# A change to a kernel

A Trainium2 kernel in raw Bass. Each change is traced through the code before it is run; then its result is given, and at the end why.

## The inputs

From the reference program:

~~~python
D_MODEL = 2048
BATCH = 1
SEQ = 256
DEPTH = 1
CHUNK = 64
Q_BLOCK = 128
EPS = 1e-6
GDN_HEADS = 6
GDN_DK = 128
GDN_DV = 128
GDN_CONV = 4
GDN_QK_W = GDN_HEADS * GDN_DK
GDN_V_W = GDN_HEADS * GDN_DV
ML_HEADS = 4
ML_DK = 128
ML_DV = 128
ML_QK_W = ML_HEADS * ML_DK
ML_V_W = ML_HEADS * ML_DV
SB_HEADS = 6
SB_DH = 128
SB_W = SB_HEADS * SB_DH
MEM_LEN = 256
XA_HEADS = 4
XA_DH = D_MODEL // XA_HEADS
D_FF = 5632
FFN_CONV = 3
IN_SIZES = (2 * GDN_QK_W + GDN_V_W,
            GDN_HEADS,
            GDN_HEADS,
            GDN_V_W,
            ML_QK_W, ML_QK_W, ML_V_W,
            ML_HEADS, ML_HEADS,
            ML_V_W,
            SB_W, SB_W, SB_W,
            3 * D_MODEL)
IN_WIDTH = sum(IN_SIZES)
BR_W = GDN_V_W + ML_V_W + SB_W
kernel_name = 'hybrid_gdn_mlstm_stickbreak_streaming_encoder'
~~~

The reference program's inputs, by name, type and shape:

~~~text
x: float32 [1, 256, 2048]
mem: float32 [1, 256, 2048]
norm_mix: float32 [1, 2048]
w_in: float32 [1, 2048, 13588]
gdn_conv: float32 [1, 4, 2304]
gdn_a_log: float32 [1, 6]
gdn_dt_bias: float32 [1, 6]
gdn_norm: float32 [1, 128]
ml_gate_bias: float32 [1, 2, 4]
ml_norm: float32 [1, 128]
w_br: float32 [1, 2048, 2048]
w_out: float32 [1, 2048, 2048]
norm_xa: float32 [1, 2048]
norm_mem: float32 [1, 2048]
xa_wq: float32 [1, 2048, 2048]
xa_wkv: float32 [1, 2048, 4096]
xa_wo: float32 [1, 2048, 2048]
xa_qnorm: float32 [1, 512]
xa_knorm: float32 [1, 512]
norm_ffn: float32 [1, 2048]
ffn_up: float32 [1, 2048, 11264]
ffn_conv: float32 [1, 3, 11264]
ffn_down: float32 [1, 5632, 2048]
~~~

## The kernel

This version passes the check below. Parts that the changes do not touch are left out, as marked.

~~~python
import math
from contextlib import ExitStack
import numpy as np
import concourse.bass as bass
from concourse import mybir
P = 128
SEQ, D = 256, 2048
TT = SEQ // P
KC = D // P
GH, MH, SH = 6, 4, 6
DK = 128
XH = 4
# ... lines 13 to 16 left out
CW = 256
# ... lines 18 to 30 left out
FM, TM_, BR, DOWN = "feature-major", "token-major", "branches", "down"
# ... lines 32 to 35 left out
STREAM = [
    ("A", "w_in", C_A, 9, FM), ("Z", "w_in", C_Z, 3, FM), ("GA", "w_in", C_G, GA_UNITS, FM),
    ("BQK", "w_in", C_QKB, 4, FM), ("BV", "w_in", C_VB, 2, TM_), ("BO", "w_in", C_O, 2, FM),
    ("CQK", "w_in", C_QKC, 6, FM), ("CV", "w_in", C_VC, 3, TM_),
    ("GB", "w_in", C_G + GA_UNITS * CW, GB_UNITS, FM),
    ("GC", "w_in", C_G + (GA_UNITS + GB_UNITS) * CW, 3 * D // CW - GA_UNITS - GB_UNITS, FM),
    ("BR", "w_br", 0, 8, BR), ("WO", "w_out", 0, 8, FM),
    ("K", "xa_wkv", 0, 8, FM), ("Q", "xa_wq", 0, 8, FM), ("V", "xa_wkv", D, 8, TM_),
    ("XO", "xa_wo", 0, 8, FM), ("UP", "ffn_up", 0, 2 * FC // 2, FM), ("DN", "ffn_down", 0, 8 * NDG, DOWN),
]
FIRST, COUNT = {}, {}
_u = 0
for _n, _w, _c, _k, _kind in STREAM:
    FIRST[_n], COUNT[_n] = _u, _k
    _u += _k
# ... lines 51 to 56 stand in the diff
    return FIRST[name] + COUNT[name] - 1
def evacuated(name, i):
    engine, n = EVAC[name], 0
# ... lines 60 to 68 stand in the diff
    name = phase_of(u)
    return name, u - FIRST[name], u % 2, u // 2, half
def first_half(name, i=0):
    return 2 * (FIRST[name] + i)
def phase_of(u):
    for n, _, _, k, _ in STREAM:
        if FIRST[n] <= u < FIRST[n] + k:
            return n
    raise ValueError(u)
def shape_masks():
    r, c = np.arange(P)[:, None], np.arange(P)[None, :]
    ident = (r == c)
    levels = [((r >> (l + 1)) == (c >> (l + 1))) & ((r >> l) % 2 == 1) & ((c >> l) % 2 == 0) for l in range(7)]
    upper = r <= c
    later = r >= c
    t = np.arange(SEQ)[None, :]
    strict = np.concatenate([r < t, r < c], 1)
    incl = np.concatenate([r <= t, r <= c], 1)
    return np.concatenate([ident, upper, later] + levels + [np.where(strict, 0, -BIG), np.where(incl, 0, BIG)],
                          1).astype(np.float32)
def build_program(nc, T, out):
    f32, f32r = mybir.dt.float32, mybir.dt.float32r
    ALU, ACT, AX = mybir.AluOpType, mybir.ActivationFunctionType, mybir.AxisListType
    ctx = ExitStack()
    with ctx:
        def sb(name, shape, dt=f32, stack=ctx):
            return stack.enter_context(nc.sbuf_tensor(name, shape, dt))
# ... lines 96 to 103 stand in the diff
        e_scope.close()
        p_scope = ExitStack()
        prob = sb("prob", [P, TT, XH, SEQ], f32, p_scope)
        p_scope.close()
        x_home = sb("x_home", [P, 2 * KC * SEQ + 32], f32r)
        x_hl = x_home[:, 8:8 + 2 * KC * SEQ].rearrange("p (j k s) -> p j k s", j=2, k=KC)
        tmp = sb("tmp", [P, 2, 1024])
        ident = sb("ident", [P, P])
        upper = sb("upper", [P, P])
        later = sb("later", [P, P])
        ones = sb("ones", [P, P])
        rstd = sb("rstd", [P, SEQ])
        vec1 = sb("vec1", [P, 74])
        vec2 = sb("vec2", [P, GDN_TAPS, 18])
        vec3 = sb("vec3", [P, FFN_TAPS, 2 * FC])
        cols = sb("cols", [P, TT, P])
        colm = sb("colm", [P, TT, MH])
        small = sb("small", [P, 128])
        r_scope = ExitStack()
        xT = sb("xT", [P, KC, SEQ], f32, r_scope)
        yT = xT
        a_scope = ExitStack()
        A = lambda name, shape, dt=f32: sb(name, shape, dt, a_scope)
# ... lines 127 to 134 left out
        slab = sb("slab", [P, 5, 12, P], f32, s_scope)
        s_scope.close()
        w_scope = ExitStack()
        gw = sb("gw", [P, KC, 2 * GH + 2 * MH], f32, w_scope)
        gw_hi = sb("gw_hi", [P, KC, P], f32r, w_scope)
        gw_lo = sb("gw_lo", [P, KC, P], f32r, w_scope)
        vecs = sb("vecs", [P, 5, P], f32, w_scope)
# ... lines 142 to 144 left out
        gates = sb("gates", [P, 3 * KC, SEQ], f32, b_scope)
        y_hl = sb("y_hl", [P, 2, KC, SEQ], f32r, b_scope)
        b_scope.close()
        c_scope = ExitStack()
        mem_hl = sb("mem_hl", [P, 2, KC, SEQ], f32r, c_scope)
        kT = sb("kT", [P, KC, SEQ], f32, c_scope)
        v_tm = sb("v_tm", [P, TT, D], f32, c_scope)
        qT = sb("qT", [P, KC, SEQ], f32, c_scope)
# ... lines 153 to 155 left out
        act_hl = sb("act_hl", [P, 2, FC, SEQ], f32r, d_scope)
        minor = sb("minor", [P, 2, SEQ], f32, d_scope)
        d_scope.close()
        bank = [ctx.enter_context(nc.psum_tensor(f"bank{i}", [P, 512], f32)) for i in range(8)]
# ... lines 160 to 192 left out
        raw_full = [sem("raw_full0"), sem("raw_full1")]
        hi_ready = sem("hi_ready")
        lo_ready = sem("lo_ready")
        half_used = sem("half_used")
        act_evac, dve_evac = sem("act_evac"), sem("dve_evac")
        evac = {"act": act_evac, "dve": dve_evac}
# ... lines 199 to 226 left out
        sb_t, sb_zv, sb_a, sb_sp, sb_r, sb_x, sb_e, sb_o, sb_y = (sem("sb_" + n) for n in (
            "t", "zv", "a", "sp", "r", "x", "e", "o", "y"))
        y_hi, y_lo, br_c, br_m, m_hi, m_lo = (sem(n) for n in ("y_hi", "y_lo", "br_c", "br_m", "m_hi", "m_lo"))
        xk_s, xk_t, xk_v, xk_a, xq_s, xq_t, xq_v, xq_a = (sem(n) for n in (
            "xk_s", "xk_t", "xk_v", "xk_a", "xq_s", "xq_t", "xq_v", "xq_a"))
        xk_r, xq_r = sem("xk_r"), sem("xq_r")
        xl_t, xl_v, xl_a, xp_v, xp_t, xp_e, xo_t, xo_h, xo_l = (sem(n) for n in (
            "xl_t", "xl_v", "xl_a", "xp_v", "xp_t", "xp_e", "xo_t", "xo_h", "xo_l"))
        f_c, f_g, f_s, f_p, f_h, f_l = (sem("ffn_" + n) for n in ("c", "g", "s", "p", "h", "l"))
        f_minor, f_scaled = sem("ffn_minor"), sem("ffn_scaled")
        ot_t, ot_e = sem("ot_t"), sem("ot_e")
        block = ctx.enter_context(nc.Block())
        @block.sync
# ... lines 240 to 249 stand in the diff
                if name == "UP":
                    with sp.Fori(0, n // 2) as i:
                        for j in range(2):
                            par, h0 = slot_of(name, j)
                            load(par, i + h0, W[w][:, :, bass.ds(i * CW + j * FF, CW)], KC)
                    return
                if name == "DN":
                    with sp.Fori(0, n // NDG) as i:
# ... lines 258 to 263 stand in the diff
                    u = u0 + i
                    pairs = (n - i) // 2
                    if u % 2 == 0 and u >= 2 and pairs > 1:
                        with sp.Fori(0, pairs) as r:
                            for j in range(2):
                                load(j, r + u // 2, W[w][:, :, bass.ds(r * (2 * CW) + (c0 + (i + j) * CW), CW)], KC)
                        i += 2 * pairs
                    else:
                        load(u % 2, u // 2, W[w][:, :, c0 + i * CW:c0 + (i + 1) * CW], KC)
                        i += 1
            c = T["shape_masks"]
            x_cols = T["x"][0].rearrange("(a p) d -> p a d", p=P)
            for j in range(2):
                sp.dma_start(x_tm[:, :, j * (D // 2):(j + 1) * (D // 2)], x_cols[:, :, j * (D // 2):(j + 1) * (D // 2)]).then_inc(x_in[j], 16)
                if j == 0:
                    sp.dma_start(ident[:, :], c[:, 0:P]).then_inc(const_in, 16)
                    sp.dma_start(vecs[0:KC, 0, :], T["norm_mix"].rearrange("o (c p) -> (o c) p", p=P)).then_inc(mix_in, 16)
            first_w = W["w_in"][:, :, C_A:C_A + CW]
            raw_0 = raw[:, 0, :].rearrange("p (k n) -> p k n", n=CW)
            sp.dma_start(raw_0[:, 0:KC // 2, :], first_w[:, 0:KC // 2, :]).then_inc(w0_in, 16)
            sp.dma_start(raw_0[:, KC // 2:KC, :], first_w[:, KC // 2:KC, :]).then_inc(raw_full[0], 16)
            load(1, 0, W["w_in"][:, :, C_A + CW:C_A + 2 * CW], KC, first=True)
            row = KC
            for name, k in (("norm_xa", 16), ("norm_mem", 16), ("norm_ffn", 16), ("xa_qnorm", 4),
                            ("xa_knorm", 4), ("gdn_norm", 1), ("ml_norm", 1)):
                sp.dma_start(vecs[row:row + k, 0, :], T[name].rearrange("o (c p) -> (o c) p", p=P)).then_inc(vec_in, 16)
                row += k
            sp.dma_start(vecs[0:72, 1, :], T["gdn_conv"][0].rearrange("t (c p) -> (t c) p", p=P)).then_inc(vec_in, 16)
            sp.dma_start(vecs[0:2 * FC, 2:5, :], T["ffn_conv"][0].rearrange("t (c p) -> c t p", p=P)).then_inc(vec_in, 16)
            sp.dma_start(nalog, T["gdn_a_log"].rearrange("o h -> h o")).then_inc(vec_in, 16)
            sp.dma_start(dtb, T["gdn_dt_bias"].rearrange("o h -> h o")).then_inc(vec_in, 16)
            sp.dma_start(ib, T["ml_gate_bias"][0, 0:1, :].rearrange("o h -> h o")).then_inc(vec_in, 16)
            sp.dma_start(fb, T["ml_gate_bias"][0, 1:2, :].rearrange("o h -> h o")).then_inc(vec_in, 16)
            sp.dma_start(gw[:, :, 0:2 * GH], W["w_in"][:, :, C_AB:C_AB + 2 * GH]).then_inc(gw_in, 16)
            sp.dma_start(gw[:, :, 2 * GH:2 * GH + 2 * MH], W["w_in"][:, :, C_IF:C_IF + 2 * MH]).then_inc(gw_in, 16)
            sp.dma_start(upper[:, :], c[:, P:2 * P]).then_inc(causal_in, 16)
            sp.dma_start(later[:, :], c[:, 2 * P:3 * P]).then_inc(causal_in, 16)
            sp.dma_start(lev[:, :, :], c[:, 3 * P:10 * P].rearrange("p (l n) -> p l n", l=7)).then_inc(lev_in, 16)
            for name, _, _, _, _ in STREAM:
                stream(name)
        def halves(tile, kind, half, slot):
            if kind == TM_:
                return tile[:, slot, half * (KC // 2) * CW:(half + 1) * (KC // 2) * CW]
            k = DG if kind == DOWN else KC
            return tile[:, slot, 0:k * CW].rearrange("p (k n) -> p k n", n=CW)[:, :, half * P:(half + 1) * P]
        def split_out(tile, kind, half):
            if kind == TM_:
                return tile[:, half, :]
            k = DG if kind == DOWN else KC
            return tile[:, half, 0:k * P].rearrange("p (k n) -> p k n", n=P)
        @block.gpsimd
        def _(pool):
            pool.memset(gw_hi[:, :, :].bitcast(f32), 0.0).then_inc(gw_zero, 1)
            pool.memset(gw_lo[:, :, :].bitcast(f32), 0.0).then_inc(gw_zero, 1)
            pool.wait_ge(hi_ready, 5)
# ... lines 319 to 321 left out
            def store_gates(i):
                name, k = ("GA", i) if i < GA_UNITS else ("GB", i - GA_UNITS)
                pool.wait_ge(act_evac, evacuated(name, k)[1])
# ... lines 325 to 345 left out
            pool.wait_ge(dve_evac, evacuated("BR", 7)[1])
            pool.dma_start(mem_tm, T["mem"][0].rearrange("(a p) d -> p a d", p=P)).then_inc(mem_in, 16)
            pool.wait_ge(dve_evac, evacuated("XO", 7)[1])
# ... lines 349 to 353 left out
            for c in range(D // CW):
                pool.wait_ge(ot_e, c + 1)
                pool.dma_start(out[0].rearrange("(a p) d -> p a d", p=P)[:, :, c * CW:(c + 1) * CW],
                               o_tm[:, :, c * CW:(c + 1) * CW]).then_inc(stored, 16)
            pool.wait_ge(stored, 16 * (D // CW))
        def each_unit(eng, name, fn, start=0, stop=None):
            u0, n = FIRST[name], COUNT[name] if stop is None else stop
            i = start
            while i < n:
                u, pairs = u0 + i, (n - i) // 2
# ... lines 364 to 373 left out
        kind_of = {n: k for n, _, _, _, k in STREAM}
        def mb(i):
            return bank[4 + i % 4]
        def xb(n):
            return bank[1 + n % 7]
        GATES = ((0, 0, GH), (32, GH, GH), (64, 2 * GH, MH), (96, 2 * GH + MH, MH))
        def up_bank(par, half):
            return bank[4 + 2 * par + half]
        def mb6(i):
            return bank[2 + i % 6]
        @block.scalar
        def _(act):
            def copy(out_, in_, func=ACT.Copy, **kw):
                return nc.scalar.activation(out_, in_, func, **kw)
            def hi_half(name, i, par, hp, half):
# ... lines 389 to 395 stand in the diff
            def first(name):
                hi(name, 0, FIRST[name] % 2, FIRST[name] // 2)
            def beside(m):
                hi_half(*half_of(m + 1))
                name, i, par, hp, _ = half_of(m - 2 if m >= 2 else 0)
# ... lines 401 to 406 stand in the diff
                if name == "BV":
                    for a in range(TT):
                        last = copy(v_b[:, a, 2 * i:2 * i + 2, 0:DK],
                                    bank[par + 2 * a][:, :].rearrange("p (x h d) -> p x h d", x=2, h=2)[:, 0])
                elif name == "CV":
# ... lines 412 to 419 stand in the diff
                        act.wait_ge(row_v, ROW_V)
                    else:
                        act.wait_ge(g_out[k % 2], 16 * (k // 2))
                    last = copy(tmp[:, k % 2, 0:512], b[:, :], ACT.Sigmoid)
                elif name == "GC":
                    last = copy(gates[:, bass.ds(i * 2 + 2 * (GA_UNITS + GB_UNITS), 2), :].rearrange("p c s -> p (c s)"), b[:, :], ACT.Sigmoid)
                else:
                    to, func = {"A": (proj[:, 0:18, :], ACT.Copy), "Z": (zs, ACT.Silu), "BQK": (qk_b, ACT.Copy),
                                "BO": (o_b, ACT.Sigmoid), "CQK": (qk_c, ACT.Copy),
                                "K": (kT, ACT.Copy), "Q": (qT, ACT.Copy)}[name]
                    last = copy(strips(to), b[:, :], func)
                last.then_inc(act_evac, 1)
            def evac_last(name):
                u = last_unit(name)
                evac_unit(name, COUNT[name] - 1, u % 2, u // 2)
# ... lines 435 to 443 left out
            def squares(k, src, c):
# ... lines 445 to 449 left out
                copy(tmp[:, 1 if c else 0, :], src[:, 4 * c:4 * c + 4, :].rearrange("p c s -> p (c s)"), ACT.Square).then_inc(n_sq, 1)
# ... lines 451 to 458 left out
            def norm_beside(k, m, src, gain, dst):
                beside(m)
                if k == 1:
                    act.wait_ge(m_lo, COUNT["BR"])
                else:
                    act.wait_ge(n_lo, 4 * k - 4)
                    act.wait_ge(dve_evac, evacuated("WO", 7)[1])
                squares(k, src, 0)
                squares(k, src, 1)
                beside(m + 1)
                squares(k, src, 2)
                beside(m + 2)
                squares(k, src, 3)
# ... lines 472 to 493 left out
            def first_weights(j, done):
                act.wait_ge(*((raw_full[0], 16) if j else (w0_in, 16)))
                ks = slice(j * (KC // 2), (j + 1) * (KC // 2))
                copy(split_out(w_hi, FM, 0)[:, ks, :], halves(raw, FM, 0, 0)[:, ks, :]).then_inc(done, 1)
# ... lines 498 to 513 left out
            first_weights(1, hi_ready)
# ... lines 515 to 522 left out
            for at, c0, k in GATES:
                last = copy(gw_hi[:, :, at:at + k], gw[:, :, c0:c0 + k])
# ... lines 525 to 623 left out
            first("BV")
            evac_last("BQK")
            rest("BV")
            first("BO")
# ... lines 628 to 690 left out
            first("BR")
            evac_last("GC")
            def merged_hi(i, par):
                act.wait_ge(br_m, i + 1)
                copy(x_hl[:, 0, bass.ds(i * 2, 2), :].rearrange("p c s -> p (c s)"), tmp[:, par, 0:512]).then_inc(m_hi, 1)
            def br_unit(i, par, hp):
                hi_half("BR", i, par, hp, 0)
                if not isinstance(i, int) or i >= 2:
# ... lines 699 to 703 left out
            merged_hi(COUNT["BR"] - 2, 1 - last_unit("BR") % 2)
            hi_half(*half_of(first_half("WO") + 1))
            merged_hi(COUNT["BR"] - 1, last_unit("BR") % 2)
# ... lines 707 to 715 left out
            norm_beside(1, m + 2, memT, g_mem, mem_hl)
# ... lines 717 to 720 left out
            m = first_half("Q")
            hi_half(*half_of(m))
            for j in range(XH + 2):
                beside(m + 2 * j)
                if j == 0:
                    act.wait_ge(n_lo, 8)
                    act.wait_ge(act_evac, evacuated("K", 7)[1])
# ... lines 728 to 736 left out
            rest("Q", 7)
# ... lines 738 to 744 left out
            m = first_half("V")
            hi_half(*half_of(m))
            beside(m)
            act.wait_ge(act_evac, evacuated("Q", 7)[1])
# ... lines 749 to 754 left out
            beside(m + 2)
            act.wait_ge(xq_v, 1)
            copy(xss, xss, ACT.Sqrt).then_inc(xq_a, 1)
            nc.scalar.preload_act_table_set("natural_log_exp_and_others")
            for p in range(XH):
                beside(m + 3 + p)
                for a in range(TT):
                    j = 2 * p + a
                    act.wait_ge(xl_v, 2 * j + 2)
                    copy(prob[:, a, p, :], mb(j)[:, 0:SEQ], ACT.Exp, bias=xmx[:, j:j + 1], scale=xss[:, j:j + 1],
                         accum_out=xsum[:, j:j + 1]).then_inc(xl_a, 1)
            for p in range(2):
                beside(m + 7 + p)
# ... lines 768 to 774 stand in the diff
                    evac_last("V")
                    hi_half(*half_of(m + 17))
                for c in cs_:
                    output_hi(c)
            def new_residual(i, par):
                act.wait_ge(dve_evac, i + evacuated("XO", 0)[1])
                if not isinstance(i, int) or i >= 2:
                    act.wait_ge(x_add, i - 1)
                copy(tmp[:, par, 0:512], xT[:, bass.ds(i * 2, 2), :].rearrange("p c s -> p (c s)"), ACT.Square).then_inc(x_sq, 1)
                for x in range(2):
                    last = copy(xg[:, bass.ds(i * 2 + x, 1), :].rearrange("p c s -> p (c s)"),
                                xT[:, bass.ds(i * 2 + x, 1), :].rearrange("p c s -> p (c s)"), scale=g_ffn[:, bass.ds(i * 2 + x, 1)])
                last.then_inc(x_g, 1)
# ... lines 788 to 800 left out
            new_residual(COUNT["XO"] - 1, last_unit("XO") % 2)
# ... lines 802 to 809 left out
            def minor_part(j, up):
                par, h0 = slot_of("UP", up)
                act.wait_ge(half_used, j * 4 + (4 * h0 + 2 * par + 2))
                act.wait_ge(dve_evac, j * 2 + evacuated("UP", up)[1] - 1)
# ... lines 814 to 816 left out
            def product_hi(j):
                act.wait_ge(f_p, j + 1)
                copy(act_hl[:, 0, bass.ds(j * 2, 2), :].rearrange("p c s -> p (c s)"), tmp[:, 1, 512:1024]).then_inc(f_h, 1)
# ... lines 820 to 837 left out
            with act.Fori(1, D // CW) as c:
# ... lines 839 to 842 left out
                copy(o_tm[:, :, bass.ds((c - 1) * CW, CW)].rearrange("p a (x d) -> p a x d", x=2),
                     bank[6][:, :].rearrange("p (a x d) -> p a x d", a=TT, x=2)).then_inc(ot_e, 1)
            act.wait_ge(ot_t, D // CW)
            copy(o_tm[:, :, D - CW:D].rearrange("p a (x d) -> p a x d", x=2),
                 bank[6][:, :].rearrange("p (a x d) -> p a x d", a=TT, x=2)).then_inc(ot_e, 1)
        class Count:
            def __init__(self, eng, sem_):
                self.eng, self.sem, self.n = eng, sem_, 0
            def __call__(self, ins):
                ins.then_inc(self.sem, 1)
                self.n += 1
            def settle(self, back=0):
                self.eng.wait_ge(self.sem, self.n - back)
        @block.vector
        def _(dve):
            v = nc.vector
            tt = v.tensor_tensor
            bc = lambda t, shape: t.to_broadcast(shape)
# ... lines 861 to 868 stand in the diff
            def first(name):
                lo(name, 0, FIRST[name] % 2, FIRST[name] // 2)
            def add_residual(name, i, par, hp):
                dve.wait_ge(half_used, hp * 4 + (2 * par + 2))
                x2 = xT[:, bass.ds(i * 2, 2), :].rearrange("p c s -> p (c s)")
                tt(x2, bank[par][:, :], x2, ALU.add).then_inc(dve_evac, 1)
            def beside(m):
                lo_half(*half_of(m + 1))
                name, i, par, hp, _ = half_of(m - 2 if m >= 2 else 0)
                if m >= 2 and m % 2 == 0 and name in ("WO", "XO"):
                    add_residual(name, i, par, hp)
            def rest(name, start=1, stop=None):
                def unit(i, par, hp):
# ... lines 882 to 893 left out
            def normed(k, src, c):
                if c >= 2:
                    dve.wait_ge(n_lo, 4 * k + c - 5)
                tt(tmp[:, c % 2, :].rearrange("p (c s) -> p c s", c=4), src[:, 4 * c:4 * c + 4, :],
                   bc(rstd[:, :].unsqueeze(1), [P, 4, SEQ]), ALU.mult).then_inc(n_n, 1)
            def lower_part(k, gain, dst, c):
                dve.wait_ge(n_hi, 4 * k + c - 3)
                for j in range(4):
                    last = v.scalar_tensor_tensor(dst[:, 1, 4 * c + j, :], tmp[:, c % 2, j * SEQ:(j + 1) * SEQ],
                                                  gain[:, 4 * c + j:4 * c + j + 1], dst[:, 0, 4 * c + j, :].bitcast(f32),
                                                  ALU.mult, ALU.subtract)
# ... lines 905 to 913 left out
            def norm_beside(k, m, src, gain, dst):
# ... lines 915 to 924 left out
                normed(k, src, 0)
                normed(k, src, 1)
                beside(m + 5)
                lower_part(k, gain, dst, 0)
                normed(k, src, 2)
                beside(m + 6)
                lower_part(k, gain, dst, 1)
                normed(k, src, 3)
# ... lines 933 to 943 left out
            def first_lower(n):
                dve.wait_ge(xn_h, n + 1)
                for x in range(2):
                    last = v.scalar_tensor_tensor(x_hl[:, 1, 2 * n + x, :], xb(n)[:, x * SEQ:(x + 1) * SEQ],
                                                  g_mix[:, 2 * n + x:2 * n + x + 1], x_hl[:, 0, 2 * n + x, :].bitcast(f32),
                                                  ALU.mult, ALU.subtract)
                last.then_inc(xn_l, 1)
            def first_weights(j, ready, done):
                dve.wait_ge(ready, 1)
                ks = slice(j * (KC // 2), (j + 1) * (KC // 2))
                tt(split_out(w_lo, FM, 0)[:, ks, :], halves(raw, FM, 0, 0)[:, ks, :],
                   split_out(w_hi, FM, 0)[:, ks, :].bitcast(f32), ALU.subtract).then_inc(done, 1)
# ... lines 956 to 980 left out
            first_weights(1, hi_ready, lo_ready)
# ... lines 982 to 991 left out
            for at, c0, k in GATES:
                last = tt(gw_lo[:, :, at:at + k], gw[:, :, c0:c0 + k], gw_hi[:, :, at:at + k].bitcast(f32), ALU.subtract)
# ... lines 994 to 1011 left out
            rv(v.scalar_tensor_tensor(rl, rf, 0.0, t1, ALU.min, ALU.subtract))
# ... lines 1013 to 1023 left out
            rv(tt(ri, ri, t1, ALU.subtract))
# ... lines 1025 to 1030 left out
            for a in range(TT):
                sl = slice(a * P, a * P + P)
                rv(v.tensor_scalar(rt[64:64 + GH, sl], g_row[:, sl], g_row[:, a * P + P - 1:a * P + P], -1.0, ALU.subtract, ALU.mult))
# ... lines 1034 to 1037 left out
            def tap_of(j, d):
                tap = GDN_TAPS - 1 - d
                if d == 0:
                    dve.wait_ge(act_evac, evacuated("A", 3 * j + 2)[1])
# ... lines 1042 to 1106 left out
            for j in range(3):
                dve.wait_ge(dec_t, j + 1)
                for x in range(2):
                    for a in range(TT):
                        h = 2 * j + x
                        v.tensor_scalar(S_L[:, a * GH + h, :], mb6(j + 3)[:, x * SEQ + a * P:x * SEQ + a * P + P],
                                        cols[:, a, 32 + h:33 + h], 0.0, ALU.subtract, ALU.max).then_inc(dec_v, 1)
# ... lines 1114 to 1129 left out
            cc(tt(S_T, bc(ident[:, :].unsqueeze(1), bshape), S_C, ALU.subtract))
# ... lines 1131 to 1134 left out
            for l in range(7):
# ... lines 1136 to 1140 left out
                elif l == 1:
# ... lines 1142 to 1144 left out
                elif l == 2:
# ... lines 1146 to 1151 left out
                for g in range(3):
                    if l == 0:
                        tt(S_U[:, 4 * g:4 * g + 4, :], bc(ident[:, :].unsqueeze(1), [P, 4, P]),
                           bank[5 + g][:, :].rearrange("p (n s) -> p n s", n=4), ALU.subtract).then_inc(d_e, 1)
# ... lines 1156 to 1171 left out
            for j in range(3):
                dve.wait_ge(a_t, j + 1)
                for x in range(2):
                    for a in range(TT):
                        h = 2 * j + x
                        av(v.tensor_scalar(S_L[:, a * GH + h, :], bank[4 + j][:, x * SEQ + a * P:x * SEQ + a * P + P],
                                           cols[:, a, 32 + h:33 + h], 0.0, ALU.subtract, ALU.min))
# ... lines 1179 to 1207 left out
            dve.wait_ge(act_evac, evacuated("Z", 2)[1])
# ... lines 1209 to 1216 left out
            first("BV")
            rest("BV")
            first("BO")
            rest("BO")
            def ml_weights(h):
                b = bank[4 + 2 * ML_PAIR[h]], bank[5 + 2 * ML_PAIR[h]]
                dve.wait_ge(ml_s, h + 1)
                v.scalar_tensor_tensor(ml_x[:, h, 0:SEQ], b[0][:, 0:SEQ], cols[:, 0, 96 + h:97 + h], pos_mask[:, 0:SEQ],
                                       ALU.subtract, ALU.add).then_inc(ml_v, 1)
                v.scalar_tensor_tensor(ml_x[:, h, SEQ:384], b[0][:, P:SEQ], cols[:, 1, 96 + h:97 + h], pos_mask[:, SEQ:384],
                                       ALU.subtract, ALU.add).then_inc(ml_v, 1)
# ... lines 1228 to 1287 left out
            for h in range(SH):
                dve.wait_ge(sb_r, h + 1)
                tt(sb_z[:, h, :], sb_z[:, h, :], mb6(h + 2)[:, 0:384], ALU.subtract).then_inc(sb_x, 1)
            for j in range(4, 9):
                beside(m + j)
            for c in range(4):
                beside(first_half("GC") + 1 + c)
                dve.wait_ge(y_hi, c + 1)
                tt(y_hl[:, 1, 4 * c:4 * c + 4, :], yT[:, 4 * c:4 * c + 4, :], y_hl[:, 0, 4 * c:4 * c + 4, :].bitcast(f32),
                   ALU.subtract).then_inc(y_lo, 1)
            rest("GC", 3)
            first("BR")
            dve.wait_ge(act_evac, evacuated("GC", COUNT["GC"] - 1)[1])
            dve.wait_ge(g_back, 16 * G_PIECES)
            def merge(i, par, hp):
                dve.wait_ge(half_used, hp * 4 + (2 * par + 2))
                if not isinstance(i, int) or i >= 2:
                    dve.wait_ge(m_lo, i - 1)
                m0, m1 = tmp[:, par, 0:512], tmp[:, par, 512:1024]
                gate = lambda j: gates[:, bass.ds(i * 2 + j * KC, 2), :].rearrange("p c s -> p (c s)")
# ... lines 1308 to 1315 left out
            def merged_lo(i, par):
                dve.wait_ge(m_hi, i + 1)
                two = lambda j: x_hl[:, j, bass.ds(i * 2, 2), :].rearrange("p c s -> p (c s)")
                tt(two(1), tmp[:, par, 0:512], two(0).bitcast(f32), ALU.subtract).then_inc(m_lo, 1)
            def br_unit(i, par, hp):
                lo_half("BR", i, par, hp, 0)
                if not isinstance(i, int) or i >= 2:
# ... lines 1323 to 1329 left out
            merged_lo(COUNT["BR"] - 2, 1 - u % 2)
            merge(COUNT["BR"] - 1, u % 2, u // 2)
            lo_half(*half_of(first_half("WO") + 1))
            merged_lo(COUNT["BR"] - 1, u % 2)
# ... lines 1334 to 1344 left out
            norm_beside(1, m + 2, memT, g_mem, mem_hl)
# ... lines 1346 to 1349 left out
            m = first_half("Q")
# ... lines 1351 to 1379 left out
            rest("Q", 7)
# ... lines 1381 to 1386 left out
            def output_lo(c):
                dve.wait_ge(xo_h, c + 1)
                tt(x_hl[:, 1, 2 * c:2 * c + 2, :].rearrange("p c s -> p (c s)"), mb(c)[:, :],
                   x_hl[:, 0, 2 * c:2 * c + 2, :].rearrange("p c s -> p (c s)").bitcast(f32), ALU.subtract).then_inc(xo_l, 1)
            m = first_half("V")
# ... lines 1392 to 1401 left out
            dve.wait_ge(xq_a, 1)
            v.reciprocal(xss, xss).then_inc(xq_v, 1)
            dve.wait_ge(xq_v, 2)
            v.tensor_scalar(xss, xss, XD ** -0.5, None, ALU.mult).then_inc(xq_v, 1)
            dve.wait_ge(xq_v, 3)
            for p in range(XH):
                for j in (2 * p, 2 * p + 1):
                    dve.wait_ge(xl_t, j + 1)
                    v.reduce_max(xmx[:, j:j + 1], mb(j)[:, 0:SEQ], AX.X).then_inc(xl_v, 1)
                    dve.wait_ge(xl_v, 2 * j + 1)
                    v.scalar_tensor_tensor(xmx[:, j:j + 1], xmx[:, j:j + 1], -1.0, xss[:, j:j + 1], ALU.mult, ALU.mult).then_inc(xl_v, 1)
                beside(m + 3 + p)
                scale_prob(2 * p)
# ... lines 1415 to 1421 stand in the diff
            def sum_residual_squares(i, par):
                dve.wait_ge(x_sq, i + 1)
                if isinstance(i, int) and i == 0:
                    v.tensor_copy(sq_sum, tmp[:, par, 0:512]).then_inc(x_add, 1)
                else:
                    dve.wait_ge(x_add, i)
                    tt(sq_sum, sq_sum, tmp[:, par, 0:512], ALU.add).then_inc(x_add, 1)
            def xo_unit(i, par, hp):
                lo_half("XO", i, par, hp, 0)
                add_residual("XO", i - 1, 1 - par, hp if par else hp - 1)
                lo_half("XO", i, par, hp, 1)
                sum_residual_squares(i - 1, 1 - par)
            each_unit(dve, "XO", xo_unit, 1, 2)
# ... lines 1435 to 1439 left out
            for c in range(8):
                dve.wait_ge(n_hi, 9 + c)
                tt(x_hl[:, 1, 2 * c:2 * c + 2, :], xg[:, 2 * c:2 * c + 2, :], x_hl[:, 0, 2 * c:2 * c + 2, :].bitcast(f32),
                   ALU.subtract).then_inc(n_lo, 1)
# ... lines 1444 to 1448 left out
            def scale_tokens(j, up):
# ... lines 1450 to 1454 left out
                elif not isinstance(j, int) or j:
# ... lines 1456 to 1459 left out
                dve.wait_ge(dve_evac, j * 2 + evacuated("UP", up)[1])
                tt(scaled.rearrange("p (c s) -> p c s", c=2), scaled.rearrange("p (c s) -> p c s", c=2),
                   bc(rstd[:, :].unsqueeze(1), [P, 2, SEQ]), ALU.mult).then_inc(f_scaled, 1)
            def taps(j, up, ds=range(FFN_TAPS)):
                done = f_g if up else f_c
                if 0 in ds:
                    dve.wait_ge(f_scaled, j * 2 + up + 1)
                    if not up and (not isinstance(j, int) or j):
                        dve.wait_ge(f_p, j)
                for d in ds:
                    for x in range(2):
                        o = tmp[:, 0, (2 * up + x) * SEQ + d:(2 * up + x + 1) * SEQ]
                        b = scaled[:, x * SEQ:(x + 1) * SEQ - d]
                        w = vec3[:, FFN_TAPS - 1 - d, bass.ds(j * 2 + (up * FC + x), 1)]
# ... lines 1474 to 1479 left out
            def product(j):
                dve.wait_ge(f_s, j + 1)
                if not isinstance(j, int) or j:
# ... lines 1483 to 1485 left out
            def product_lo(j):
                dve.wait_ge(f_h, j + 1)
                two = lambda k: act_hl[:, k, bass.ds(j * 2, 2), :].rearrange("p c s -> p (c s)")
                tt(two(1), tmp[:, 1, 512:1024], two(0).bitcast(f32), ALU.subtract).then_inc(f_l, 1)
# ... lines 1490 to 1515 left out
            def finish(c, par):
                dve.wait_ge(half_used, c * (2 * NDG) + (2 * FIRST["DN"] + 2 * NDG))
                if not isinstance(c, int) or c >= 2:
                    dve.wait_ge(ot_t, c - 1)
                for x in range(2):
                    last = tt(tmp[:, par, x * SEQ:(x + 1) * SEQ], bank[par + 2 * x][:, 0:SEQ],
                              x_back[:, bass.ds(c * 2 + x, 1), :].rearrange("p c s -> p (c s)"), ALU.add)
# ... lines 1523 to 1528 left out
                        finish(c - 1, 1 - par)
            down_pair(1, 1)
            down_pair(2, 0)
            down_pair(3, 1)
            with dve.Fori(2, 4) as r:
                down_pair(r * 2, 0)
                down_pair(r * 2 + 1, 1)
            finish(7, 1)
        @block.tensor
        def _(pe):
            mm = nc.tensor.matmul
            def three(o, w, x, start, stop):
                mm(o, w[0], x[0], start=start, stop=False)
# ... lines 1542 to 1548 stand in the diff
                    before = phase_of(u)
                    e, n = evacuated(before, u - FIRST[before])
                    pe.wait_ge(evac[e], n)
                else:
                    e, n = evacuated(name, 0)
                    pe.wait_ge(evac[e], i + (n - 2))
# ... lines 1555 to 1561 stand in the diff
                        for a in range(TT):
                            x = [acts[:, j, kk, a * P:(a + 1) * P] for j in range(2)]
                            last = three(bank[par + 2 * a][:, 0:CW], x, w, kk == 0, kk == KC - 1)
                else:
                    cuts = (0, GH, GH + MH, KC) if kind == BR else (0, KC)
                    for k in range(KC if name == "UP" else 0):
                        if ready and k % ready[2] == 0:
                            pe.wait_ge(ready[0], ready[1] + k // ready[2] + 1)
                        o = up_bank(par, half)
                        mm(o[:, :].rearrange("p (j s) -> p j s", j=2), w_hi[:, half, k * P:(k + 1) * P], acts[:, :, k, :],
                           start=k == 0, stop=False)
                        last = mm(o[:, SEQ:2 * SEQ], w_lo[:, half, k * P:(k + 1) * P], acts[:, 0, k, :], start=False, stop=k == KC - 1)
                    for k in range(0 if name == "UP" else KC):
# ... lines 1575 to 1577 left out
                        w = [t[:, half, k * P:(k + 1) * P] for t in (w_hi, w_lo)]
                        last = three(bank[par + 2 * g][:, half * SEQ:(half + 1) * SEQ], w, [acts[:, j, k, :] for j in range(2)],
                                     k == cuts[g], k + 1 == cuts[g + 1])
                last.then_inc(half_used, 1)
            def product_half(m, acts=x_hl, ready=None):
                name, i, par, hp, half = half_of(m)
                if half == 0:
                    wait_bank(name, i)
                half_unit(name, i, par, hp, half, acts, ready)
            def project(name, acts, start=0, stop=None):
                def unit(i, par, hp):
                    wait_bank(name, i)
                    for half in range(2):
                        half_unit(name, i, par, hp, half, acts)
                stop = COUNT[name] if stop is None else stop
# ... lines 1593 to 1595 left out
            def transposes(k, src, gs):
                for g in gs:
                    if g >= 4:
                        pe.wait_ge(tin_d if g % 2 else tin_e, 4 * k + g // 2 - 1)
                    for c in range(4):
                        cc = 4 * (g // 2) + c
                        last = nc.tensor.transpose(mb(g)[:, c * P:(c + 1) * P], src[:, g % 2, cc * P:(cc + 1) * P], ident[:, :])
                    last.then_inc(tin_t, 1)
            def norm_beside(k, m, acts):
                product_half(m, acts)
                product_half(m + 1, acts)
                product_half(m + 2, acts)
# ... lines 1608 to 1611 left out
                for j in range(3, 8):
                    product_half(m + j, acts)
# ... lines 1614 to 1635 left out
            for k in range(KC):
                if k == 0:
                    pe.wait_ge(w0_l, 1)
                elif k == KC // 2:
                    pe.wait_ge(lo_ready, 1)
                if k % 2 == 0:
                    pe.wait_ge(xn_l, k // 2 + 1)
                w = [t[:, 0, k * P:(k + 1) * P] for t in (w_hi, w_lo)]
                last = three(bank[0][:, 0:SEQ], w, [x_hl[:, j, k, :] for j in range(2)], k == 0, k == KC - 1)
# ... lines 1645 to 1655 left out
            for k in range(KC):
                last = three(bank[4][:, 0:SEQ], [t[:, k, :] for t in (gw_hi, gw_lo)], [x_hl[:, j, k, :] for j in range(2)],
# ... lines 1658 to 1793 left out
            def to_features(b, j, src, sem_):
                for x in range(2):
                    for a in range(TT):
                        last = nc.tensor.transpose(b[:, x * SEQ + a * P:x * SEQ + (a + 1) * P], src(2 * j + x, a), ident[:, :])
# ... lines 1798 to 1816 left out
            pe.wait_ge(act_evac, evacuated("BV", 1)[1])
# ... lines 1818 to 1846 left out
            for h in range(SH):
                if h == 4:
                    pe.wait_ge(act_evac, evacuated("CV", 2)[1])
# ... lines 1850 to 1882 left out
            product_half(m, mem_hl, (n_lo, 0, 4))
            norm_beside(2, m + 1, mem_hl)
            product_half(m + 9, mem_hl)
            project("K", mem_hl, 5)
            m = first_half("Q")
# ... lines 1888 to 1895 left out
            project("Q", x_hl, 4)
# ... lines 1897 to 1913 left out
            def output(c):
                h = c // 2
                pe.wait_ge(act_evac, evacuated("V", c)[1])
                if c >= 4:
                    pe.wait_ge(xo_l, c - 3)
                for x in range(2):
                    f = 2 * c + x
                    for mk in range(TT):
                        last = mm(mb(c)[:, x * SEQ:(x + 1) * SEQ], v_tm[:, mk, f * P:(f + 1) * P], probT[:, mk, h, :],
                                  start=mk == 0, stop=mk == TT - 1)
                last.then_inc(xo_t, 1)
            m = first_half("V")
            pe.wait_ge(xk_v, 3 * XH)
            product_half(m, mem_hl)
            product_half(m + 1, mem_hl)
            query_sums(0)
            query_sums(1)
            product_half(m + 2, mem_hl)
            query_sums(2)
            query_sums(3)
            for p in range(XH):
                if p == 1:
                    pe.wait_ge(xq_v, 1)
                elif p > 1:
                    pe.wait_ge(xl_a, 2 * p - 2)
                logits(2 * p)
                logits(2 * p + 1)
                product_half(m + 3 + p, mem_hl)
            for p in range(2):
                pe.wait_ge(xl_a, 6 + 2 * p)
                prob_transposes(2 * p)
                prob_transposes(2 * p + 1)
                product_half(m + 7 + p, mem_hl)
            pe.wait_ge(xp_e, 2)
            output(0)
            output(1)
            product_half(m + 9, mem_hl)
            pe.wait_ge(xp_e, 4)
# ... lines 1952 to 1962 stand in the diff
            output(7)
            m = first_half("XO")
            product_half(m, x_hl, (xo_l, 0, 2))
            product_half(m + 1, x_hl)
            project("XO", x_hl, 1)
            m = first_half("UP")
            product_half(m, x_hl, (n_lo, 8, 2))
            pe.wait_ge(x_add, COUNT["XO"])
            for x in range(2):
                last = mm(bank[3][:, 0:SEQ], ones[:, :], sq_sum[:, x * SEQ:(x + 1) * SEQ], start=x == 0, stop=x == 1)
            last.then_inc(x_ss, 1)
            product_half(m + 1, x_hl)
            project("UP", x_hl, 1)
            pe.wait_ge(f_l, FC // 2 - 1)
            def down_pair(c, par):
                if not isinstance(c, int) or c >= 2:
                    pe.wait_ge(dve_evac, c + (evacuated("DN", 0)[1] - 2))
                for g in range(NDG):
                    for half in range(2):
                        pe.wait_ge(lo_ready, c * (2 * NDG) + (2 * FIRST["DN"] + 2 * g + half + 1))
                        for k in range(DG):
                            if isinstance(c, int) and c == 0 and g * DG + k == FC - 2:
                                pe.wait_ge(f_l, FC // 2)
                            w = [t[:, half, k * P:(k + 1) * P] for t in (w_hi, w_lo)]
                            x = [act_hl[:, j, g * DG + k, :] for j in range(2)]
                            last = three(bank[par + 2 * half][:, 0:SEQ], w, x, g + k == 0, g * DG + k == FC - 1)
                        last.then_inc(half_used, 1)
                    if g == 1 and not (isinstance(c, int) and c == 0):
                        finished(c - 1, 1 - par)
            def finished(c, par):
                pe.wait_ge(dve_evac, c + evacuated("DN", 0)[1])
                if not isinstance(c, int) or c >= 1:
# ... lines 1995 to 2011 left out
def kernel(**inputs):
# ... lines 2013 to 2017 left out
    T = {n[3:]: nc.dram_tensor(n, a.shape, mybir.dt.from_np(a.dtype), kind="ExternalInput").ap() for n, a in arrays.items()}
    out = nc.dram_tensor("out", (1, SEQ, D), mybir.dt.float32, kind="ExternalOutput").ap()
# ... lines 2020 to 2022 left out
~~~

## The check

Each version is built for the chip and then run in the instruction-level simulator with its race detector on. The run must end, and the outputs must be finite and agree with the reference within bounds. A version can fail by a data race, a semaphore race, a deadlock, NaN or inf, wrong values, a read of memory that it has not written, or a refusal by the build. The simulator fills memory that was never written with NaN and refuses most reads of bytes that still belong to an earlier tile.

## Change 1, to the kernel above

~~~diff
--- before.py
+++ after.py
@@ -51,6 +51,10 @@
 UNITS = _u
 EVAC = {n: "act" for n in ("A", "Z", "BQK", "BV", "BO", "CQK", "CV", "GA", "GB", "GC", "K", "V", "Q")}
 EVAC.update({n: "dve" for n in ("BR", "WO", "XO", "UP", "DN")})
+WIDE_V = 6
+VW = 2 * CW
+def value_bank(i):
+    return (0, 0, 1, 1, 0, 0, 1, 0)[i]
 def slot_of(name, k):
     return (FIRST[name] + k) % 2, (FIRST[name] + k) // 2
 def last_unit(name):
@@ -60,9 +64,9 @@
     for m, _, _, k, kind in STREAM:
         per = NDG if kind == DOWN else 1
         if m == name:
-            return engine, n + i // per + 1
+            return engine, n + (i // per if m != "V" else max(i // 2, i - 3)) + 1
         if EVAC[m] == engine:
-            n += k // per
+            n += k // per if m != "V" else k - WIDE_V // 2
     raise ValueError(name)
 def half_of(m):
     u, half = divmod(m, 2)
@@ -96,8 +100,10 @@
         def sem(name):
             return ctx.enter_context(nc.semaphore(name))
         raw = sb("raw", [P, 2, KC * CW])
-        w_hi = sb("w_hi", [P, 2, KC * P], f32r)
-        w_lo = sb("w_lo", [P, 2, KC * P], f32r)
+        w_hi_home = sb("w_hi_home", [P, 2, KC * P + 64], f32r)
+        w_lo_home = sb("w_lo_home", [P, 2, KC * P + 64], f32r)
+        w_hi, w_lo = w_hi_home[:, :, 0:KC * P], w_lo_home[:, :, 0:KC * P]
+        wv_hi, wv_lo = w_hi_home[:, :, 16:16 + KC * P], w_lo_home[:, :, 16:16 + KC * P]
         e_scope = ExitStack()
         x_back = sb("x_back", [P, KC, SEQ], f32, e_scope)
         o_tm = sb("o_tm", [P, TT, D], f32, e_scope)
@@ -240,10 +246,10 @@
         def _(sp):
             W = {n: T[n][0].rearrange("(k p) n -> p k n", p=P) for n in ("w_in", "w_br", "w_out", "xa_wq", "xa_wkv", "xa_wo", "ffn_up")}
             down = T["ffn_down"][0].rearrange("(g k p) n -> g p k n", p=P, k=DG)
-            def load(par, half, src, kc, first=False):
+            def load(par, half, src, kc, width=CW, first=False):
                 if not first:
                     sp.wait_ge(lo_ready, half * 4 + (2 * par - 2))
-                sp.dma_start(raw[:, par, 0:kc * CW].rearrange("p (k n) -> p k n", n=CW), src).then_inc(raw_full[par], 16)
+                sp.dma_start(raw[:, par, 0:kc * CW].rearrange("p (k n) -> p k n", n=width), src).then_inc(raw_full[par], 16)
             def stream(name):
                 u0, n = FIRST[name], COUNT[name]
                 _, w, c0, _, kind = next(s for s in STREAM if s[0] == name)
@@ -258,6 +264,14 @@
                         for g in range(NDG):
                             par, h0 = slot_of(name, g)
                             load(par, i * (NDG // 2) + h0, down[g][:, :, bass.ds(i * CW, CW)], DG)
+                    return
+                if name == "V":
+                    for i in range(n):
+                        if i < WIDE_V:
+                            k0, n0 = i % 2 * (KC // 2), c0 + i // 2 * VW
+                            load((u0 + i) % 2, (u0 + i) // 2, W[w][:, k0:k0 + KC // 2, n0:n0 + VW], KC, VW)
+                        else:
+                            load((u0 + i) % 2, (u0 + i) // 2, W[w][:, :, c0 + i * CW:c0 + (i + 1) * CW], KC)
                     return
                 i = 2 if name == "A" else 0
                 while i < n:
@@ -389,7 +403,8 @@
                 act.wait_ge(raw_full[par], hp * 16 + 16)
                 if not (isinstance(hp, int) and 2 * hp + par == 0):
                     act.wait_ge(half_used, hp * 4 + (2 * par + half - 1))
-                copy(split_out(w_hi, kind_of[name], half), halves(raw, kind_of[name], half, par)).then_inc(hi_ready, 1)
+                copy(split_out(wv_hi if name == "V" else w_hi, kind_of[name], half),
+                     halves(raw, kind_of[name], half, par)).then_inc(hi_ready, 1)
             def hi(name, i, par, hp):
                 for half in range(2):
                     hi_half(name, i, par, hp, half)
@@ -401,6 +416,8 @@
                 if m >= 2 and m % 2 == 0 and EVAC[name] == "act":
                     evac_unit(name, i, par, hp)
             def evac_unit(name, i, par, hp):
+                if name == "V" and i < WIDE_V and i % 2 == 0:
+                    return
                 act.wait_ge(half_used, hp * 4 + (2 * par + 2))
                 b = bank[par]
                 strips = lambda t: t[:, bass.ds(i * 2, 2), :].rearrange("p c s -> p (c s)")
@@ -412,8 +429,9 @@
                     for a in range(TT):
                         last = copy(v_c[:, a, i * CW:(i + 1) * CW], bank[par + 2 * a][:, 0:CW])
                 elif name == "V":
+                    n0, n = (i // 2 * VW, VW) if i < WIDE_V else (i * CW, CW)
                     for a in range(TT):
-                        last = copy(v_tm[:, a, bass.ds(i * CW, CW)], bank[par + 2 * a][:, 0:CW])
+                        last = copy(v_tm[:, a, n0:n0 + n], bank[value_bank(i) + 2 * a][:, 0:n])
                 elif name in ("GA", "GB"):
                     k = i + (GA_UNITS if name == "GB" else 0)
                     if k < 2:
@@ -768,7 +786,7 @@
                 for h in (2 * p, 2 * p + 1):
                     act.wait_ge(xp_t, h + 1)
                     copy(probT[:, 0:TT, h, :], mb(h)[:, :].rearrange("p (m s) -> p m s", m=TT)).then_inc(xp_e, 1)
-            for j, cs_ in ((9, (0, 1)), (10, (2, 3)), (11, (4,)), (12, ()), (13, (5,)), (14, ()), (15, (6,)), (16, (7,))):
+            for j, cs_ in ((9, (0, 1)), (10, (2, 3)), (11, ()), (12, ()), (13, (4,)), (14, (5,)), (15, (6,)), (16, (7,))):
                 if j < 16:
                     beside(m + j)
                 else:
@@ -861,8 +879,9 @@
             def lo_half(name, i, par, hp, half):
                 dve.wait_ge(hi_ready, hp * 4 + (2 * par + half + 1))
                 kind = kind_of[name]
-                tt(split_out(w_lo, kind, half), halves(raw, kind, half, par),
-                   split_out(w_hi, kind, half).bitcast(f32), ALU.subtract).then_inc(lo_ready, 1)
+                upper_w, lower_w = (wv_hi, wv_lo) if name == "V" else (w_hi, w_lo)
+                tt(split_out(lower_w, kind, half), halves(raw, kind, half, par),
+                   split_out(upper_w, kind, half).bitcast(f32), ALU.subtract).then_inc(lo_ready, 1)
             def lo(name, i, par, hp):
                 for half in range(2):
                     lo_half(name, i, par, hp, half)
@@ -1415,7 +1434,7 @@
                 scale_prob(2 * p + 1)
             beside(m + 7)
             beside(m + 8)
-            for j, cs_ in ((9, (0, 1)), (10, (2, 3)), (11, (4,)), (12, ()), (13, (5,)), (14, ()), (15, (6,)), (16, (7,))):
+            for j, cs_ in ((9, (0, 1)), (10, (2, 3)), (11, ()), (12, ()), (13, (4,)), (14, (5,)), (15, (6,)), (16, (7,))):
                 for c in cs_:
                     output_lo(c)
                 beside(m + j)
@@ -1542,7 +1561,14 @@
                 mm(o, w[0], x[1], start=False, stop=False)
                 return mm(o, w[1], x[0], start=False, stop=stop)
             def wait_bank(name, i):
-                if isinstance(i, int) and i < 2:
+                if name == "V":
+                    if i < WIDE_V and i % 2:
+                        return
+                    if i >= 4:
+                        pe.wait_ge(act_evac, evacuated("V", {4: 1, 6: 3, 7: 5}[i])[1])
+                    else:
+                        pe.wait_ge(act_evac, evacuated("Q", COUNT["Q"] - 1 - value_bank(i + 2))[1])
+                elif isinstance(i, int) and i < 2:
                     u = FIRST[name] + i - 2
                     if u < 0:
                         return
@@ -1555,7 +1581,15 @@
             def half_unit(name, i, par, hp, half, acts, ready=None):
                 kind = kind_of[name]
                 pe.wait_ge(lo_ready, hp * 4 + (2 * par + half + 1))
-                if kind == TM_:
+                if name == "V":
+                    n, ks = (VW, KC // 4) if i < WIDE_V else (CW, KC // 2)
+                    for k in range(ks):
+                        kk = (i % 2 * (KC // 2) if i < WIDE_V else 0) + half * ks + k
+                        w = [t[:, half, k * n:(k + 1) * n] for t in (wv_hi, wv_lo)]
+                        for a in range(TT):
+                            x = [acts[:, j, kk, a * P:(a + 1) * P] for j in range(2)]
+                            last = three(bank[value_bank(i) + 2 * a][:, 0:n], x, w, kk == 0, kk == KC - 1)
+                elif kind == TM_:
                     for k in range(KC // 2):
                         kk = half * (KC // 2) + k
                         w = [t[:, half, k * CW:(k + 1) * CW] for t in (w_hi, w_lo)]
@@ -1952,11 +1986,11 @@
             output(2)
             output(3)
             product_half(m + 10, mem_hl)
-            output(4)
             product_half(m + 11, mem_hl)
             product_half(m + 12, mem_hl)
+            output(4)
+            product_half(m + 13, mem_hl)
             output(5)
-            product_half(m + 13, mem_hl)
             product_half(m + 14, mem_hl)
             output(6)
             product_half(m + 15, mem_hl)
~~~

### Trace

1. The diff, in order.
 - Constants: `WIDE_V = 6`, `VW = 512`, and `value_bank` giving 0,0,1,1,0,0,1,0 for V units 0..7.
 - `evacuated`: V gives `max(i // 2, i - 3) + 1`, total `k - 3`.
 - `w_hi`/`w_lo` become views of homes 64 elements wider per half; `wv_hi`/`wv_lo` are views at offset 16.
 - `load` gets `width`; the V stream is unrolled, with six loads of 8 k-rows by 512 and two of 16 by 256, on `raw` and `raw_full`.
 - `hi_half`/`lo_half` use the wv views for V.
 - `evac_unit` skips even wide units and copies 512 columns from banks `value_bank(i) + 2a`.
 - The output schedules on ACT, DVE and PE are shifted.
 - `wait_bank` and `half_unit` get V branches, on `act_evac` and banks 0..3.

2. Unit numbers. The G columns make 3*2048/256 = 24 units whatever GA_UNITS and GB_UNITS are. The units before BR are 9+3+4+2+2+6+3+24 = 53. Thus BR = 53..60, WO = 61..68, K = 69..76, Q = 77..84, V = 85..92, XO starts at 93. V unit 0 has par 1 and hp 42. Q unit 6 is u = 83, par 1; Q unit 7 is u = 84, par 0.

3. Shapes. A wide load fills `raw[:, par, 0:4096]` viewed as 8 by 512, and its source is 8 by 512. `halves` for TM_ takes 2048 flat elements, which is four k-rows of 512. `half_unit` uses ks = 4, n = 512, so k*n reaches 2048. For i = 0, half 1, kk is 4..7; for i = 1, kk is 8..15. Start is at kk = 0 and stop at kk = 15, so one group spans both units. The output is 512 fp32, exactly one bank, which the Trainium skill's PSUM page allows. The wv view ends at 16 + 2048 = 2064, below 2112. Growth is 1 KiB in all. `first=True` is passed by keyword, so the inserted `width` does not displace it. These close.

4. Does the shifted view break the reuse of w rows? Half g waits `half_used >= g - 1` in `hi_half`, so half g-2, the last user of the same row, is done. The shift stays inside the row of that half, since each row is 2112 wide. For V unit 0 half 0 the wait is 168+2+0-1 = 169, which covers Q7 half 0. It closes, also at V to XO.

5. Evacuation counts. V1 is n+1, V3 is n+2, V5 is n+3, V6 is n+4, V7 is n+5, and the total added is 5. ACT increments at units 1, 3, 5, 6, 7. Output(4) reads features 8 and 9, columns 1024..1279, in pair 2, and `evacuated("V", 4)` gives max(2,1)+1 = 3. Output(6) gives 4 and output(7) gives 5. These agree.

6. Does the new output order deadlock? PE issues m+12, then output(4), which needs the evacuation of unit 5. ACT does that in `beside(m+12)`, after `hi_half(m+13)`, which needs halves through m+11. PE has done those. ACT runs `output_hi(4)` after `beside(m+13)`, whose hi m+14 needs m+12 done. DVE runs `output_lo(4)` before lo m+14, while lo m+13 came from its j = 12 step. For j = 14, output(5) follows m+13, and hi m+15 needs m+13. For j = 15, output(6) needs V6, evacuated in ACT's `beside(m+14)`. No cycle appears.

7. Bank waits within V. Unit 4 (banks 0, 2) waits V1, the last user of bank 0. Unit 6 (banks 1, 3) waits V3. Unit 7 (banks 0, 2) waits V5. XO unit 0 has par 1, bank 1, and waits u = 91, which is V6 on bank 1. XO unit 1 waits V7 on bank 0. All match.

8. Bank waits into V. Q's half_unit writes `bank[par + 2*g]` with g = 0, so Q6 lies in bank 1 and Q7 in bank 0. V unit 0 writes `bank[value_bank(0) + 2a]`, banks 0 and 2. Its wait is `evacuated("Q", COUNT["Q"] - 1 - value_bank(i + 2))`; value_bank(2) = 1, so it waits Q6, the bank 1 user. V unit 2 writes banks 1 and 3 and waits 7 - value_bank(4) = Q7. The first wait therefore does not name the Q unit that occupies bank 0.

9. Does something else order V0 half 0 after Q7's evacuation? The ACT order is `hi_half(*half_of(m))`, then `beside(m)`. That does `hi_half` of m+1 first, then `evac_unit` of half_of(m-2) = Q7, reading `b = bank[par]` = bank 0. PE's V0 half 0 needs `lo_ready >= 168+2+0+1 = 171`. That follows `hi_ready` 171, which ACT raises in `hi_half(m)`, before the Q7 copy. The semaphore chain thus hangs on an ACT instruction earlier than the read. `pe.wait_ge(xk_v, 3 * XH)` counts DVE's key work of the K heads, whose last printed source is K; nothing printed links it to Q7. `query_sums(0)` is called only after m and m+1. ACT's own wait on `evacuated("Q", 7)` comes after `beside(m)` and holds only ACT.

10. Could the DVE path include the order? `lo_half` waits only `hi_ready`. DVE's lines just before lo of m are left out, so an extra wait there cannot be ruled out; no printed line provides one.

11. Consequence. Q7's half 1 ends on PE, and ACT then runs hi m+1 and the copy of `bank[0][:, :]` into qT. Meanwhile DVE can finish lo m, and PE's first matmul with start writes `bank[0][:, 0:512]`. The write and the read touch the same bytes, unordered. The Trainium skill's PSUM page states that TensorE writing while ScalarE reads the same bank and quadrant is a collision and must be guarded by a semaphore. In the earlier code V0 used par 1, banks 1 and 3, and Q6 was the right unit to wait for.

12. Weighing. Counts, shapes, weight rows and output ordering close. The V0 bank wait is off by one unit: it covers Q6 where bank 0 still holds Q7. The race detector should report the PE write of bank 0 against ACT's read of it before wrong query values are ever compared. The forecast is a data race.

Verdict before the run: it fails with a data race (chance of passing: 5 in 100).

### Result

The version failed with a data race.

~~~text
PsumBankConflict: PSUM bank conflict (core 0): Activation READ(bank0) and the earlier PE WRITE(bank0) both use PSUM bank 0, partitions 0-31, and nothing orders them: the earlier instruction is PE instruction #8787 and engine Activation is only synchronized with PE instructions through #8778.
Prior Instruction I-13109 :  PE Matmult out=[dt.float32@bank0_set:[[512, 128], [1, 512]]] in=[dt.float32r@w_hi_home_set+528:[[4224, 128], [1, 512]], dt.float32r@mem_hl_set+4352:[[8192, 128], [1, 128]]] start_tensor_calc=False stop_tensor_calc=False tile_size=(128, 128) tile_position=(0, 0) 
Current Instruction I-1649 : ACT Activation wait:S[half_used]>=170 out=[dt.float32@qT_set+3584:[[4096, 128], [1, 512]]] in=[dt.float32@bank0_set:[[512, 128], [1, 512]], 0, 1, 0] func=ActivationFunctionType.Copy  update:S[act_evac]++1
~~~

## Trying a fix

Steps 8 and 9 found it. I-13109 (`w_hi_home_set+528`, `mem_hl_set+4352`) is V unit 0 in bank 0; I-1649 (`qT_set+3584`, `half_used` 170) copies Q unit 7. `value_bank(i + 2)` swaps both V waits; `value_bank(i)` names each bank's Q unit.

~~~diff
--- before.py
+++ after.py
@@ -1568,5 +1568,5 @@
                         pe.wait_ge(act_evac, evacuated("V", {4: 1, 6: 3, 7: 5}[i])[1])
                     else:
-                        pe.wait_ge(act_evac, evacuated("Q", COUNT["Q"] - 1 - value_bank(i + 2))[1])
+                        pe.wait_ge(act_evac, evacuated("Q", COUNT["Q"] - 1 - value_bank(i))[1])
                 elif isinstance(i, int) and i < 2:
                     u = FIRST[name] + i - 2
~~~

V unit 0 now waits for Q unit 7 on bank 0, and V unit 2 for Q unit 6 on bank 1. The stronger wait should not deadlock: ACT needs `half_used` 170 for the half before the copy and for the copy itself, and PE has raised it by then. Counts and space stay as they were. The remaining risk is a left-out use of banks 2 or 3, or a fault hidden behind this one. Chance of passing: 90 in 100.

The patched version passed the check.

The run confirms that V unit 0's wait was the fault and that nothing else in the change fails the check; it was not run on a chip. The patch cures the fault: V unit 0 now waits for the copy of the last Q unit out of bank 0, an order the program needs. V unit 2 now waits for Q unit 6 in bank 1, but that half of the swap was no fault: ACT copies Q unit 6 before Q unit 7 and counts both on `act_evac`, so the old wait for Q unit 7 covered it too. The wide loads and the new output order stay. The printed code shows no other place to mend.

## Why change 1 failed

The rule comes from the code: a new occupant may not be written into a bank before the last one is evacuated. Before the change, V unit 0 had par 1, and the general wait on `u = FIRST[name] + i - 2` named the Q unit of that same bank, since bank and wait both followed the unit's parity.

The Trainium skill's PSUM page says TensorE writing while ScalarE reads one bank and quadrant raises a collision and gives mostly wrong read data, so on a chip the copy of Q7 into `qT` could be wrong whenever the two overlap.

The trace in hindsight. Steps 8 and 9 decided it, and they hold. Steps 9 and 10 rested partly on left-out lines: the `xk_v` increments and DVE's lines before lo of m. The message settles that doubt, since it finds nothing that orders the PE write and the ACT read. The first result says nothing about the new output order of step 6; the pass of the patched version supports it in the simulator.

To carry over. When a change gives units their own bank table instead of `par`, check at the phase boundary that each first write into a bank is ordered after the evacuation of that bank's last occupant from the previous phase. A wait for a later count of the same semaphore serves as well, and an earlier one does not.
